# A change to a kernel

A Trainium2 kernel in raw Bass. Each change is traced through the code before it is run; then its result is given, and at the end why.

## The inputs

From the reference program:

~~~python
D_MODEL = 1024
BATCH = 1
SEQ = 1024
DEPTH = 1
DEC_BATCH = 1
DEC_SEQ = 32
PAST_LEN = 512
CHUNK = 64
HEAD_DIM = 64
FOX_HEADS = 8
SWA_HEADS = 8
SWA_KV_HEADS = 2
SWA_GROUP = SWA_HEADS // SWA_KV_HEADS
WINDOW = 128
WIN_CHUNKS = WINDOW // CHUNK
NUM_BUCKETS = 32
MAX_DISTANCE = 128
D_FF = 2816
CONV_W = 3
Q_BLOCK = 128
RMS_EPS = 1e-6
FORGET_BIAS_INIT = 3.0
FOX_W = FOX_HEADS * HEAD_DIM
SWA_W = SWA_HEADS * HEAD_DIM
SWA_KV_W = SWA_KV_HEADS * HEAD_DIM
IN_W = 3 * FOX_W + FOX_HEADS + SWA_W + 2 * SWA_KV_W + 2 * D_MODEL
SCALE = HEAD_DIM ** -0.5
kernel_name = 'hybrid_fox_swa_convffn_stream'
_drawn_inputs = setup_inputs
def setup_inputs(seed: int = 0) -> dict:
    key = jax.random.key(seed)
    ks = jax.random.split(key, 24)
    def nrm(k, shape, scale):
        return jax.random.normal(k, shape, jnp.float32) * scale
    return {
        'x_prompt': nrm(ks[0], (BATCH, SEQ, D_MODEL), 1.0),
        'x_sample': nrm(ks[1], (DEC_BATCH, DEC_SEQ, D_MODEL), 1.0),
        'cache_fox_k': nrm(ks[2], (DEPTH, DEC_BATCH, PAST_LEN, FOX_HEADS, HEAD_DIM), 1.0),
        'cache_fox_v': nrm(ks[3], (DEPTH, DEC_BATCH, PAST_LEN, FOX_HEADS, HEAD_DIM), 1.0),
        'cache_fox_logf': jax.nn.log_sigmoid(FORGET_BIAS_INIT + nrm(ks[4], (DEPTH, DEC_BATCH, PAST_LEN, FOX_HEADS), 1.0)),
        'cache_swa_k': nrm(ks[5], (DEPTH, DEC_BATCH, WINDOW, SWA_KV_HEADS, HEAD_DIM), 1.0),
        'cache_swa_v': nrm(ks[6], (DEPTH, DEC_BATCH, WINDOW, SWA_KV_HEADS, HEAD_DIM), 1.0),
        'state_ffn_conv': nrm(ks[7], (DEPTH, DEC_BATCH, CONV_W - 1, D_FF), 1.0),
        'rel_bias': nrm(ks[8], (NUM_BUCKETS, SWA_HEADS), 0.5),
        'norm_mix_pre': 1.0 + nrm(ks[9], (DEPTH, D_MODEL), 0.05),
        'norm_mix_post': 1.0 + nrm(ks[10], (DEPTH, D_MODEL), 0.05),
        'norm_ffn_pre': 1.0 + nrm(ks[11], (DEPTH, D_MODEL), 0.05),
        'norm_ffn_post': 1.0 + nrm(ks[12], (DEPTH, D_MODEL), 0.05),
        'w_in': nrm(ks[13], (DEPTH, D_MODEL, IN_W), D_MODEL ** -0.5),
        'fox_f_bias': FORGET_BIAS_INIT + nrm(ks[14], (DEPTH, FOX_HEADS), 0.5),
        'swa_sinks': nrm(ks[15], (DEPTH, SWA_HEADS), 0.5),
        'w_proj_fox': nrm(ks[16], (DEPTH, FOX_W, D_MODEL), FOX_W ** -0.5),
        'w_proj_swa': nrm(ks[17], (DEPTH, SWA_W, D_MODEL), SWA_W ** -0.5),
        'w_o': nrm(ks[18], (DEPTH, D_MODEL, D_MODEL), D_MODEL ** -0.5),
        'w_up': nrm(ks[19], (DEPTH, D_MODEL, 2 * D_FF), D_MODEL ** -0.5),
        'conv_w': nrm(ks[20], (DEPTH, CONV_W, D_FF), CONV_W ** -0.5),
        'conv_b': nrm(ks[21], (DEPTH, D_FF), 0.02),
        'w_down': nrm(ks[22], (DEPTH, D_FF, D_MODEL), D_FF ** -0.5),
    }
def setup_inputs(seed=0):
    import zlib
    import numpy as np
    out = dict(_drawn_inputs(seed))
    spreads = {}
    factors = {'swa_sinks': 8.0, 'conv_b': 4.812}
    for name, (base, spread) in spreads.items():
        noise = np.random.default_rng([zlib.crc32(name.encode()), seed]).standard_normal(out[name].shape)
        drawn = base * np.exp(spread * noise) if base else spread * noise
        out[name] = jnp.asarray(drawn.astype(out[name].dtype))
    for name, factor in factors.items():
        out[name] = (out[name] * factor).astype(out[name].dtype)
    return out
~~~

## The kernel

This version passes the check below. Parts that the changes do not touch are left out, as marked.

~~~python
import numpy as np
import concourse.bass as bass
from concourse import mybir
F32 = mybir.dt.float32
F32R = mybir.dt.float32r
ALU = mybir.AluOpType
ACT = mybir.ActivationFunctionType
AX = mybir.AxisListType
P = 128
D = 1024
KT = D // P
SEQ, DEC, PAST, WIN = 1024, 32, 512, 128
TOK = SEQ + DEC
NT = SEQ // P
# ... lines 15 to 19 left out
FT = FF // P
# ... lines 21 to 33 left out
SLABS = [("f", 0)]
# ... lines 35 to 49 left out
SLAB = {name: n for n, name in enumerate(SLABS)}
# ... lines 51 to 55 left out
S_WS, S_FFN = SLAB["ws", 0], len(SLABS)
NRAW, NSPL = 2, 3
HB = TOK // 2
CB = HB // 2
PLAIN = 3
PRODUCTS = ["P1", "P6", "P2", "P7", "P5", "P4", "P3"]
PLAIN_ORDER = [("u", 0, 0), ("u", 0, 1), ("v", 0, 0), ("v", 0, 1), ("u", 1, 0), ("v", 1, 0), ("u", 1, 1), ("v", 1, 1)]
# ... lines 63 to 69 stand in the diff
def split_tokens(c):
    return c * CH, (CH if c < 2 else CH2P), (0 if c < 2 else DEC)
def width(b, r):
    return SPAN * b + P * (r + 1)
def halves(b, r):
# ... lines 75 to 80 left out
def program(nc, x_prompt, x_sample, cache_fox_k, cache_fox_v, cache_fox_logf, cache_swa_k, cache_swa_v,
            state_ffn_conv, rel_bias, norm_mix_pre, norm_mix_post, norm_ffn_pre, norm_ffn_post, w_in,
            fox_f_bias, swa_sinks, w_proj_fox, w_proj_swa, w_o, w_up, conv_w, conv_b, w_down,
# ... lines 84 to 92 left out
    def place(name, shape, dt=F32, offset=None):
        size = 4 * int(np.prod(shape[1:]))
        o = at[0] if offset is None else offset
        if offset is None:
            at[0] += (size + 31) // 32 * 32
        return nc.alloc_sbuf_tensor_at(name, shape, dt, offset=o), o
# ... lines 99 to 108 left out
    raw, _ = place("raw", [P, NRAW, KT, P])
# ... lines 110 to 117 left out
    R3 = at[0]
    ot32, _ = place("ot32", [P, PAIRS, TOK], offset=R2)
    ktn, o2 = place("ktn", [P, TOK], offset=o_oth)
    vqn, o2 = place("vqn", [P, TOK], offset=o2 + 4 * TOK)
    rowsn, o2 = place("rowsn", [P, NT + 1, P], offset=o2 + 4 * TOK)
# ... lines 123 to 143 left out
    lsr, o2 = place("lsr", [HEADS, 5, TOK], offset=R3 + 16 * D)
    clt, o2 = place("clt", [HEADS, PAST], offset=o2 + 20 * TOK)
    assert o2 + 4 * PAST <= R3 + 44 * D
    cln, o2 = place("cln", [P, 4, HEADS], offset=R3 + 52 * D)
    cvn, o2 = place("cvn", [FT, 6, P], offset=o2 + 128)
    relb, o2 = place("relb", [32, HEADS], offset=o2 + 24 * P)
    oneh, o2 = place("oneh", [32, RELS], offset=o2 + 32)
    relt, o2 = place("relt", [HEADS, RELS], offset=o2 + 4 * RELS)
    ls0, o2 = place("ls0", [HEADS, TOK], offset=o2 + 4 * RELS)
    cum, o2 = place("cum", [HEADS, SEQ + SKEYS], offset=o2 + 4 * TOK)
# ... lines 154 to 157 left out
    fresh, o2 = place("fresh", [P, 512], offset=o_ssb)
    nsc, o2 = place("nsc", [P, 2, SKEYS], offset=o2 + 2048)
    qbd, o2 = place("qbd", [P, PAIRS, P], offset=o2 + 8 * SKEYS)
    ktc, o2 = place("ktc", [P, PAIRS, SKEYS], offset=o2 + 16 * P)
    pss, o2 = place("pss", [P, 2, SKEYS], offset=o2 + 16 * SKEYS)
    pts, o2 = place("pts", [P, 5, P], offset=o2 + 8 * SKEYS)
    assert o2 + 20 * P <= o_gst
    gm, o2 = place("gm", [P, 2, TOK], offset=o_ssb)
# ... lines 166 to 168 left out
    ptw_h, o2 = place("ptw_h", [P, 2, 512], F32R, offset=o_ssb + 32 * SPAN)
    ptw_l, o2 = place("ptw_l", [P, 2, 512], F32R, offset=o2 + 4096)
# ... lines 171 to 173 left out
    kwn, o2 = place("kwn", [P, 2, P], offset=o_oth + 8 * TOK)
    vwn, o2 = place("vwn", [P, 2, P], offset=o2 + 1024)
    kwt, o2 = place("kwt", [P, WKEYS], offset=o2 + 1024)
    bsw, o2 = place("bsw", [P, 2, WKEYS], offset=o2 + 4 * WKEYS)
    qg, o2 = place("qg", [P, P], offset=o2 + 8 * WKEYS)
    psw, o2 = place("psw", [P, 2, WKEYS], offset=o2 + 512)
    ptsw, o2 = place("ptsw", [P, 2, 2, P], offset=o2 + 8 * WKEYS)
    assert o2 + 16 * P <= R3
    m_h, _ = place("m_h", [P, KT, TOK], F32R, offset=R3)
    m_l, _ = place("m_l", [P, KT, TOK], F32R, offset=R3 + 4 * KT * TOK)
    wo = [place(f"wo{k}", [P, 2, D], F32R, offset=R1 + 8 * D * k)[0] for k in range(KT - 1)]
    o2 = R1 + 7 * 8 * D
# ... lines 186 to 188 left out
    assert o2 + 28 * CH <= R2 and CH <= 2 * SPAN
    wo_last_h, o2 = place("wo_last_h", [P, D], F32R, offset=R3 + 8 * KT * TOK)
    assert o2 + 4 * D <= nc.sbuf_usable_end
    wo_last_l = [place(f"wo_last_l{e}", [P, 512], F32R, offset=R1 + 7 * 8 * D + 2048 * e)[0] for e in range(2)]
    xt, o2 = place("xt", [P, 2, D], offset=R2)
    x1, o2 = place("x1", [P, 2, D], offset=o2 + 8 * D)
    h2n, o2 = place("h2n", [P, D], offset=o2 + 8 * D)
    junk2, o2 = place("junk2", [P, D], offset=o2 + 4 * D)
    g_post, o2 = place("g_post", [P, D], offset=o2 + 4 * D)
    g_ffn, o2 = place("g_ffn", [P, D], offset=o2 + 4 * D)
    assert o2 + 4 * D <= R3
    tb = []
    for i in range(3):
        o2 = R1 + 32 * HB * i
        tb.append((place(f"tb{i}_h", [P, 4, HB], F32R, offset=o2)[0], place(f"tb{i}_l", [P, 4, HB], F32R, offset=o2 + 16 * HB)[0],
                   place(f"tb{i}_f", [P, 4, HB], offset=o2 + 16 * HB)[0]))
    o_up = R1 + 96 * HB
    ws_h, o2 = place("ws_h", [P, 4, P], F32R, offset=o_up)
    ws_l, o2 = place("ws_l", [P, 4, P], F32R, offset=o2 + 2048)
    uext, o2 = place("uext", [P, 2, TOK + 4], offset=o2 + 2048)
    uv0, o2 = place("uv0", [P, TOK + GAP], offset=o2 + 8 * (TOK + 4))
    assert o2 + 4 * (TOK + GAP) <= R2
    uv1, o2 = place("uv1", [P, TOK + GAP], offset=R2)
    conv0, o2 = place("conv0", [P, TOK + GAP], offset=o2 + 4 * (TOK + 8))
    p1s, o2 = place("p1s", [P, HB], offset=o2 + 4 * (TOK + 8))
    u2s, o2 = place("u2s", [P, HB], offset=o2 + 4 * HB)
    u3s, o2 = place("u3s", [P, HB], offset=o2 + 4 * HB)
    t1f, o2 = place("t1f", [P, 4, HB], offset=o2 + 4 * HB)
    sw4, o_sw4 = place("sw4", [P, 4, 512], offset=o2 + 16 * HB)
    assert o_sw4 + 8192 <= R3
# ... lines 219 to 226 stand in the diff
        wd_h.append(ring_h[:, i].rearrange("p k c -> p (k c)") if i < NSPL else
                    place(f"wd{i}_h", [P, D], F32R, offset=o2)[0])
        wd_l.append(ring_l[:, i].rearrange("p k c -> p (k c)") if i < NSPL else
                    place(f"wd{i}_l", [P, D], F32R, offset=o2 + 4 * D)[0])
    yraw, o2 = place("yraw", [P, NY, 3 * P], offset=R1)
    yt_h, o2 = place("yt_h", [P, NY, 3 * P], F32R, offset=o2 + 12 * NY * P)
# ... lines 233 to 243 stand in the diff
    ident_in = sem("ident_in")
    gbc_in = sem("gbc_in")
    setup_in = sem("setup_in")
    raw_in = [sem(f"raw_in{i}") for i in range(NRAW)]
# ... lines 248 to 259 left out
    t_free = sem("t_free")
# ... lines 261 to 310 left out
    up_full = sem("up_full")
    up_act = sem("up_act")
    up_dve = sem("up_dve")
    w_high = sem("w_high")
    w_ready = sem("w_ready")
    sums_made = sem("sums_made")
    t_sum = [sem(f"t_sum{i}") for i in range(4)]
    t_hi = [sem(f"t_hi{i}") for i in range(4)]
    t_ready = [sem(f"t_ready{i}") for i in range(4)]
    y_done = sem("y_done")
    y_out = [sem("y_out0"), sem("y_out1")]
# ... lines 322 to 327 stand in the diff
    uext_zero = sem("uext_zero")
    down_full = sem("down_full")
    down_free = sem("down_free")
    fin_in = sem("fin_in")
    fin_sq = sem("fin_sq")
# ... lines 333 to 349 left out
        def link(self, ins):
            ins.then_inc(self.s, 1)
            self.v = self.v + 1
            self.eng.wait_ge(self.s, self.v)
# ... lines 354 to 369 left out
        return len(PLAIN_ORDER) * f + PLAIN_ORDER.index((kind_, t, c)) + 1
    def act_evicted(f, what, c):
        return len(PLAIN_ORDER) * PLAIN + 4 * (f - PLAIN) + dict(p1=0, c11=2)[what] + c + 1
    def dve_evicted(f, what, c):
        return 10 * (f - PLAIN) + 2 * ["u2", "u3", "c22", "c21", "c12"].index(what) + c + 1
# ... lines 375 to 381 stand in the diff
    def prompt_tiles(r):
        return [t for t in ROUNDS[r] if t < NT]
    def pieces(t, c):
        t0 = HB * t + CB * c
        if t0 + CB <= SEQ:
# ... lines 387 to 391 left out
    for n in range(S_FFN):
# ... lines 393 to 399 left out
    for n in range(S_FFN):
# ... lines 401 to 416 left out
        elif s in (-1, 3) or s > NU + 2:
# ... lines 418 to 458 left out
    SW_TI = [T_SWA + sum(sw_turns(i) for i in range(j)) + (j >= KW_STEP - 1) for j in range(len(SWU) + 1)]
    T_KW = SW_TI[KW_STEP - 1] - 1
    T_MIX = SW_TI[-1]
# ... lines 462 to 512 left out
    HALVES = 2 * (NT + 1)
# ... lines 514 to 518 left out
    with nc.Block() as block:
        def flat(slot):
            return slot.rearrange("p k c -> p (k c)")
        @block.sync
        def _(sp):
            def load(n, count_expr, dst, src):
                sp.wait_ge(slab_split, count_expr)
                sp.dma_start(dst, src).then_inc(raw_in[n % NRAW], 16)
            def slab_load(n):
                wait(sp, slab_split, n - NRAW + 1)
# ... lines 529 to 531 left out
                sp.dma_start(dst, src).then_inc(raw_in[n % NRAW], 16)
            for t in range(NT + 1):
                sp.dma_start(xin[0:rows(t), t, :], tok_rows(xp, xs, t)).then_inc(x_in[t], 16)
# ... lines 535 to 538 left out
            with nc.allow_non_contiguous_dma(reason="a few numbers"):
                sp.dma_start(smallf[0:HEADS, 0:1], fox_f_bias.rearrange("a h -> h a")).then_inc(forget_in, 16)
# ... lines 541 to 550 left out
            with nc.allow_non_contiguous_dma(reason="a few numbers"):
                for dst, src in loads:
                    sp.dma_start(dst, src).then_inc(setup_in, 16)
            assert SETUP == 16 * len(loads), len(loads)
            for n in range(3, S_FFN):
                slab_load(n)
            def up_load(f, j):
                n = S_FFN + 2 * f + j
                if f == 0:
                    sp.wait_ge(slab_split, n - NRAW + 1)
                elif f - 1 < PLAIN:
                    sp.wait_ge(slab_split, n - NRAW + 1)
                else:
# ... lines 564 to 576 stand in the diff
            def y_load(j):
                r, k = divmod(j, FT)
                s = j % NY
                if j < NY:
                    sp.wait_ge(up_full, product_done(FT - 1, "P7", 1))
                else:
                    sp.wait_ge(down_read, j - NY + 1)
                if r == 0:
                    sp.wait_ge(y_out[k % 2], 16 * (k // 2 + 1))
                t = prompt_tiles(r)
                sp.dma_start(yraw[:, s, 0:P * len(t)], d_y[k][:, P * t[0]:P * t[0] + P * len(t)]).then_inc(y_in[s], 16)
                if NT in ROUNDS[r]:
                    sp.dma_start(yraw[:, s, 2 * P:2 * P + DEC], d_y[k][:, SEQ + GAP:]).then_inc(y_in[s], 16)
            up_load(0, 0)
            up_load(0, 1)
            up_load(1, 0)
            up_load(1, 1)
            for f in range(FT):
                for j in range(2):
                    if f + 2 < FT:
# ... lines 597 to 608 stand in the diff
                down_load(j)
                if j == 10:
                    sp.wait_ge(up_full, UP_ALL)
                    sp.dma_start(g_fin[:, :], norm_ffn_post.to_broadcast([P, D])).then_inc(fin_in, 16)
                    for s in range(2):
                        sp.wait_ge(x1_out[s], 16 * (5 - s))
                    sp.dma_start(xlast[:, :], tok_rows(y_prompt[0], y_sample[0], NT - 1)).then_inc(x_last, 16)
            sp.wait_ge(misc_dve, MD_TAILS)
            for w in range(2):
                sp.dma_start(cv_p[0, 0, w].rearrange("(f r) -> f r", r=P), tlt[:, w, :]).then_inc(outs, 16)
                sp.dma_start(cv_s[0, 0, w].rearrange("(f r) -> f r", r=P), tlt[:, 2 + w, :]).then_inc(outs, 16)
            for e in range(2):
                cols_e = slice(512 * e, 512 * e + 512)
                sp.wait_ge(last_rows, e + 1)
                sp.dma_start(tok_rows(y_prompt[0], y_sample[0], NT - 1)[:, cols_e], acc[:, NT - 1, cols_e]).then_inc(outs, 16)
            sp.wait_ge(outs, 16 * 6)
            sp.wait_ge(outs_add, 16 * NT)
            sp.wait_ge(outs2, 64)
            sp.wait_ge(kv_out, 64 * (PAIRS + 1))
        def weight_block(f, name):
            n = S_FFN + 2 * f
            ru, rv = flat(raw[:, n % NRAW]), flat(raw[:, (n + 1) % NRAW])
# ... lines 631 to 640 left out
        def _(pool):
            order = Order(pool, pool_seq)
            order.link(nc.gpsimd.memset(zero, 0.0))
            order.link(nc.gpsimd.memset(power, -0.5))
            def split(src, high, low):
                order.link(nc.gpsimd.tensor_tensor(high, src, zero.to_broadcast(list(src.shape)), ALU.add))
                nc.gpsimd.tensor_tensor(low, src, high.bitcast(F32), ALU.subtract).then_inc(slab_split, 1)
# ... lines 648 to 664 left out
            for n in range(S_FFN):
                pool.wait_ge(raw_in[n % NRAW], 16 * (n // NRAW + 1))
                name, k = SLABS[n]
                if name != "wo":
                    if n >= NSPL:
                        pool.wait_ge(chunk_full, slab_end(S_WS if SLABS[n] == ("ws", 3) else n - NSPL))
                    if n == S_F:
                        high, src = ring_h[:, n, :, 0:FLOW], raw[:, n, :, 0:FLOW]
                        order.link(nc.gpsimd.tensor_tensor(high, src, zero.rearrange("p (k c) -> p k c", c=1)
                                                           .to_broadcast([P, KT, FLOW]), ALU.add))
                        nc.gpsimd.tensor_tensor(ring_h[:, n, :, FLOW:FLOW + HEADS], src[:, :, 0:HEADS],
                                                high[:, :, 0:HEADS].bitcast(F32), ALU.subtract).then_inc(slab_split, 1)
# ... lines 677 to 680 left out
                else:
                    pool.wait_ge(wo_high, k + 1)
                    if k == KT - 1:
                        for e in range(2):
                            pool.wait_ge(m_sum, 3 * KT - 3 + e)
                            cols_e = slice(512 * e, 512 * e + 512)
                            nc.gpsimd.tensor_tensor(wo_last_l[e][:, :], flat(raw[:, n % NRAW])[:, cols_e],
                                                    wo_last_h[:, cols_e].bitcast(F32), ALU.subtract
                                                    ).then_inc(slab_split if e else wo_half, 1)
                        continue
                    nc.gpsimd.tensor_tensor(wo[k][:, 1, :], flat(raw[:, n % NRAW]), wo[k][:, 0, :].bitcast(F32),
                                            ALU.subtract).then_inc(slab_split, 1)
            for t in range(NT + 1):
                mix_scales(t)
                if t % 2 and t // 2 < 2:
                    n = S_FFN + t // 2
                    pool.wait_ge(raw_in[n % NRAW], 16 * (n // NRAW + 1))
                    pool.wait_ge(chunk_full, CHUNKS)
                    ring_split(n)
            def plain_slabs(f):
                for j in range(2):
                    n = S_FFN + 2 * f + j
                    pool.wait_ge(raw_in[n % NRAW], 16 * (n // NRAW + 1))
                    if n - NSPL >= S_FFN:
                        g, i = divmod(n - NSPL - S_FFN, 2)
                        pool.wait_ge(up_full, plain_done(g, (6, 7)[i]))
# ... lines 707 to 718 stand in the diff
                    pool.wait_ge(raw_in[(n + i) % NRAW], 16 * ((n + i) // NRAW + 1))
                ru, rv = flat(raw[:, n % NRAW]), flat(raw[:, (n + 1) % NRAW])
                order.link(nc.gpsimd.tensor_tensor(sw4[:, 0, :], rv[:, 0:512], rv[:, 512:1024], ALU.add))
                order.link(nc.gpsimd.tensor_tensor(sw4[:, 1, :], sw4[:, 0, :], ru[:, 0:512], ALU.subtract))
                nc.gpsimd.tensor_tensor(sw4[:, 2, :], ru[:, 0:512], rv[:, 0:512], ALU.subtract)
                nc.gpsimd.tensor_tensor(sw4[:, 3, :], ru[:, 512:1024], sw4[:, 1, :], ALU.subtract).then_inc(sums_made, 1)
            def weight_lows(f):
                for i, name in enumerate(PRODUCTS):
                    pool.wait_ge(w_high, 7 * (f - PLAIN) + i + 1)
                    h, l, x = weight_block(f, name)
# ... lines 729 to 738 stand in the diff
            for f in range(PLAIN, FT):
                weight_sums(f)
                weight_lows(f)
            def add_rows(n):
                t = DOWN[n]
                pool.wait_ge(fin_norm, n + 1)
                pool.dma_start(tok_rows(y_prompt[0], y_sample[0], t), acc[0:rows(t), t, :], accum_op=ALU.add
# ... lines 746 to 749 left out
                pool.wait_ge(fin_eps, n + 1)
                nc.gpsimd.tensor_tensor(stat[0:r, 27 + t:28 + t], stat[0:r, 40 + t:41 + t], power[0:r, :], ALU.pow
                                        ).then_inc(scale_ready, 1)
            for s in range(2):
# ... lines 754 to 761 stand in the diff
                        final_scale(n)
                    if j == at_step + 4:
                        add_rows(n)
            for n in range(len(FINALS), NT + 1):
# ... lines 766 to 769 left out
        def _(pe):
# ... lines 771 to 778 left out
            def dense_chunk(n, c, k_tiles=KT, xh=ht_h, xl=ht_l, col=0, q=None):
                q = position(n, c) if q is None else q
# ... lines 781 to 783 left out
                wh = flat(ring_h[:, s]).rearrange("p (k c) -> p k c", k=k_tiles)
                wl = flat(ring_l[:, s]).rearrange("p (k c) -> p k c", k=k_tiles)
# ... lines 786 to 791 left out
            def transposes(blocks):
                b = tbank(ti[0])
                wait(pe, t_free, ti[0] - (3 if ti[0] < T_PRE else 1))
# ... lines 795 to 799 left out
            def dense_half(n, c, i):
                q = position(n, c)
                if i == 0:
                    pe.wait_ge(slab_split, n + 1)
                    pe.wait_ge(t_free, 6 * (c + 1))
# ... lines 805 to 810 left out
            def forget_dense(c):
                q = position(S_F, c)
                pe.wait_ge(slab_split, S_F + 1)
                pe.wait_ge(t_free, 6 * (c + 1))
# ... lines 815 to 834 left out
            pe.wait_ge(t_free, T_PRE)
# ... lines 836 to 873 left out
            def values(v):
# ... lines 875 to 878 left out
                pe.wait_ge(t_free, at_unit[2 * v + 1] + len(halves(b, 1)))
# ... lines 880 to 941 left out
            for g in range(2):
# ... lines 943 to 946 left out
                pe.wait_ge(t_free, T_SMP + 8 + 2 * g + 2)
# ... lines 948 to 983 left out
            def sw_values(j):
                g, qb = SWU[j]
                pe.wait_ge(t_free, SW_TI[j] + sw_turns(j))
# ... lines 987 to 1004 left out
            def sample_values():
                pe.wait_ge(t_free, SW_TI[SMP_J] + 2)
# ... lines 1007 to 1077 left out
            def plain_products(f):
                for i, (kind_, t, c) in enumerate(PLAIN_ORDER):
# ... lines 1080 to 1086 left out
                    if f == 0:
                        if i == 5:
                            mix_transposes(NT)
                        pe.wait_ge(t_free, T_MIX + (10 if t == 0 else 14 if c == 0 else HALVES))
# ... lines 1091 to 1098 left out
                    mm.then_inc(up_full, 1)
            def half_product(f, name, c, b, xh, xl, fresh_bank):
# ... lines 1101 to 1105 left out
                mm.then_inc(up_full, 1)
            def split_products(f):
# ... lines 1108 to 1111 left out
                if first:
                    pe.wait_ge(t_ready[2], 1)
# ... lines 1114 to 1122 left out
                if first:
                    pe.wait_ge(t_ready[3], 1)
# ... lines 1125 to 1127 left out
                if first:
                    pe.wait_ge(t_ready[1], 1)
# ... lines 1130 to 1135 left out
                if first:
                    pe.wait_ge(t_ready[0], 1)
# ... lines 1138 to 1170 left out
            for r in range(len(ROUNDS)):
                last = r == len(ROUNDS) - 1
                for q in range(FT + (LAG if last else 0)):
# ... lines 1174 to 1179 left out
                    for pos in range(3):
# ... lines 1181 to 1184 left out
                        if pos == 0:
                            pe.wait_ge(wd_ready, j + 1)
# ... lines 1187 to 1194 left out
        def _(act):
            order = Order(act, act_seq)
            cp = ACT.Copy
            def copy(out, in_, scale=1.0):
                return nc.scalar.activation(out, in_, cp, scale=scale)
            act.dma_start(gbc[:, :], norm_mix_pre.to_broadcast([P, D])).then_inc(gbc_in, 16)
# ... lines 1201 to 1212 left out
            def forget_lows(c):
                q = position(S_F, c)
                act.wait_ge(chunk_full, q + 1)
                copy(ls1[:, CH * c:CH * c + CH], bank[q % 3][FLOW:FLOW + HEADS, 0:CH]).then_inc(forget_low, 1)
# ... lines 1217 to 1235 left out
            def fold_low(v, w):
                act.wait_ge(pv_full, v + 1)
                wait(act, pv_free, v)
                copy(otmp[0:HD, 0:w], bank[7][HD:P, 0:w]).then_inc(pv_low, 1)
            def gate_store(i, c):
# ... lines 1241 to 1244 left out
                copy(gst[:, j % 2, :], bank[q % 3][:, 0:CH]).then_inc(freed_act, 1)
                act.wait_ge(freed_act, reads["act"][q + 1])
                act.dma_start(d_gate[i][:, CH * c:CH * c + CH], gst[:, j % 2, :]).then_inc(gate_out[j % 2], 16)
            def query_highs(n, c, q_out, h0, sample):
# ... lines 1249 to 1255 left out
                copy(q_out[HD:P, h0 + 1, t0:t0 + w], b[HD:P, 0:w], SCALE).then_inc(hi_done, 1)
# ... lines 1257 to 1283 left out
            def head_queries(p, h):
# ... lines 1285 to 1289 left out
                copy(qf[HD * h:HD * h + HD, h, :], q[HD * h:HD * h + HD, 0:SEQ], SCALE).then_inc(qhi, 1)
            def head_values(p, h):
                act.wait_ge(kv_rows, 2 * p + 2)
                wait(act, pv_full, (p - 1) * V_PAIR + V_PAIR // 2 * (h + 1))
                copy(vhl[:, :, h, 0:HD], rowsn[:, 0:NT, HD * h:HD * h + HD]).then_inc(vhi, 1)
            def out_high(i):
                act.wait_ge(pv_free, V_PAIR * (i + 1))
                copy(ot_h[:, i, 0:SEQ], ot32[:, i, 0:SEQ]).then_inc(ot_high, 1)
            def sw_out_high(i):
                act.wait_ge(pv_free, V_SW + (NT if i < 2 else len(SWU)))
                copy(ot_h[:, i, 0:SEQ], ot32[:, i, 0:SEQ]).then_inc(ot_high, 1)
# ... lines 1301 to 1433 left out
            for s in range(SW_STEPS):
                if s == NT - 1:
                    act.wait_ge(freed_dve, reads["dve"][slab_end(SLAB["sq", 3])])
                    copy(qs[:, PAIRS + 2, :], ktn[:, SEQ:TOK], SCALE)
                    copy(qs[:, PAIRS + 3, :], vqn[:, SEQ:TOK], SCALE).then_inc(hi_done, 1)
# ... lines 1439 to 1481 left out
            def merge_high(i):
                j, c = divmod(i, 3)
                act.wait_ge(m_sum, i + 1)
                copy(m_h[:, j, CH * c:CH * c + CH], merge_bank(i)[:, 0:CH]).then_inc(mh_done, 1)
            W_HIGHS = [1, 3, 5, 9, 12, 15, 18, 21]
            def out_weight_high(k):
                n = SLAB["wo", k]
                act.wait_ge(raw_in[n % NRAW], 16 * (n // NRAW + 1))
                high = wo_last_h[:, :] if k == KT - 1 else wo[k][:, 0, :]
                copy(high, flat(raw[:, n % NRAW])).then_inc(wo_high, 1)
# ... lines 1492 to 1511 left out
            act.dma_start(g_post[:, :], norm_mix_post.to_broadcast([P, D])).then_inc(g_in[0], 16)
            act.dma_start(xt[:, 0, :], tok_rows(xp, xs, 0)).then_inc(xt_in[0], 16)
            act.dma_start(g_ffn[:, :], norm_ffn_pre.to_broadcast([P, D])).then_inc(g_in[1], 16)
# ... lines 1515 to 1541 left out
            def plain_evict(f, i):
                kind_, t, c = PLAIN_ORDER[i]
                act.wait_ge(up_full, plain_done(f, i))
# ... lines 1545 to 1555 left out
            def weight_high(f, name):
                if name == "P1":
                    n = S_FFN + 2 * f
                    act.wait_ge(raw_in[n % NRAW], 16 * (n // NRAW + 1))
                if name == "P6":
                    act.wait_ge(sums_made, f - PLAIN + 1)
                if name == "P4":
                    n = S_FFN + 2 * f + 1
                    act.wait_ge(raw_in[n % NRAW], 16 * (n // NRAW + 1))
                if f > PLAIN:
                    act.wait_ge(up_full, product_done(f - 1, name, 1))
                else:
                    act.wait_ge(up_full, dict(P1=plain_done(PLAIN - 2, 7), P2=plain_done(PLAIN - 2, 7),
# ... lines 1569 to 1572 left out
                copy(h, x).then_inc(w_high, 1)
            def token_high(i):
                act.wait_ge(t_sum[i], 1)
                if i == 1:
                    act.wait_ge(up_full, plain_done(PLAIN - 1, 7))
                    copy(m_h[:, 0:4, HB:TOK], t1f[:, :, :]).then_inc(t_hi[i], 1)
                else:
                    g = {2: 0, 3: 1, 0: 2}[i]
                    copy(tb[g][0][:, :, :], tb[g][2][:, :, :]).then_inc(t_hi[i], 1)
            def p1_out(f, c):
                act.wait_ge(up_full, product_done(f, "P1", c))
                if f > PLAIN:
                    act.wait_ge(up_dve, dve_evicted(f - 1, "c21", c))
                copy(p1s[:, CB * c:CB * c + CB], bank[c][:, 0:CB]).then_inc(up_act, 1)
            def c11_out(f, c):
                act.wait_ge(up_full, product_done(f, "P2", c))
                if c == 0:
                    u_free(f)
                copy(uext[:, f % 2, GAP + CB * c:GAP + CB * c + CB], bank[c][:, 0:CB]).then_inc(up_act, 1)
            def y_high(j):
                s = j % NY
                r = j // FT
                act.wait_ge(y_in[s], y_landed(j))
                if j >= NY:
                    act.wait_ge(down_read, j - NY + 1)
                w = P * len(prompt_tiles(r))
                if NT in ROUNDS[r]:
# ... lines 1600 to 1607 stand in the diff
                    act.wait_ge(up_full, product_done(FT - 1, "P2", 1))
                elif j == 3:
                    act.wait_ge(w_ready, blocks_made(FT - 1, "P3"))
                elif j < 6:
# ... lines 1612 to 1618 stand in the diff
                for i in range(len(PLAIN_ORDER)):
                    plain_evict(f, i)
                    if f == 0 and i == 4:
                        mix_high(NT)
                    if f == 1 and i == 1:
# ... lines 1624 to 1664 left out
            act.wait_ge(up_full, UP_ALL)
            def final_square(n):
# ... lines 1667 to 1670 left out
                if t == NT:
                    copy(junk3[0:DEC, :], acc[DEC:2 * DEC, NT, :]).then_inc(fin_fold, 1)
# ... lines 1673 to 1697 left out
        def _(dve):
            order = Order(dve, dve_seq)
# ... lines 1700 to 1704 left out
            def lows(i, outs):
                dve.wait_ge(t_high, HIGHS[i + 1])
                o, b, h = outs(tbank(i))
                V.tensor_tensor(o, b, h.bitcast(F32), ALU.subtract).then_inc(t_free, 1)
# ... lines 1709 to 1717 left out
            def forget_chunk(c):
# ... lines 1719 to 1721 left out
                V.scalar_tensor_tensor(ls0[:, CH * c:CH * c + CH], bank[q % 3][0:HEADS, 0:CH], smallf[0:HEADS, 0:1],
                                       ls1[:, CH * c:CH * c + CH], ALU.add, ALU.add).then_inc(freed_dve, 1)
# ... lines 1724 to 1747 left out
            V.tensor_scalar(lsr[:, 2, :], lsr[:, 1, :], 1.0, None, ALU.add).then_inc(misc_dve, 1)
# ... lines 1749 to 1771 left out
            V.tensor_tensor_scan(cum[:, SEQ + PAST:], ones[:, 0:DEC], lsr[:, 0, SEQ:TOK],
                                 cum[:, SEQ + PAST - 1:SEQ + PAST], ALU.mult, ALU.subtract).then_inc(misc_dve, 1)
# ... lines 1774 to 1784 left out
            def stage_rows(dst, i0):
                for i, (t, m) in enumerate(((0, 4), (4, 4), (8, 1))):
                    dve.wait_ge(t_full, i0 + i + 1)
                    r = rows(t)
                    V.tensor_copy(dst[0:r, t:t + m, :],
                                  tbank(i0 + i)[0:r, 0:P * m].rearrange("p (t c) -> p t c", c=P)).then_inc(t_free, 1)
                dve.wait_ge(t_free, i0 + 3)
# ... lines 1792 to 1804 left out
            def head_query_lows(p, h):
# ... lines 1806 to 1809 left out
                V.scalar_tensor_tensor(qf[lo_rows, h, :], q[hi_rows, 0:SEQ], SCALE, qf[hi_rows, h, :].bitcast(F32),
                                       ALU.mult, ALU.subtract).then_inc(kq_ready, 1)
            def head_value_lows(p, h):
                f = 2 * p + h
                dve.wait_ge(vhi, f + 1)
                V.tensor_tensor(vhl[:, :, h, HD:P], rowsn[:, 0:NT, HD * h:HD * h + HD],
                                vhl[:, :, h, 0:HD].bitcast(F32), ALU.subtract).then_inc(v_ready, 1)
# ... lines 1817 to 1831 left out
            for p in range(PAIRS):
                for s in range(NU + 4 if p == LAST else NU):
# ... lines 1834 to 1867 left out
                    if g >= 4 and g % 2 == 0:
# ... lines 1869 to 1873 left out
                        V.tensor_tensor(ot32[a:a + HD, pv, SPAN * b:SPAN * b + SPAN], bank[7][0:HD, 0:SPAN],
                                        otmp[0:HD, 0:SPAN], ALU.add).then_inc(pv_free, 1)
# ... lines 1876 to 1905 left out
            for i in range(8):
                dve.wait_ge(t_full, T_SMP + i + 1)
                o, w = (0, PAST) if i % 2 == 0 else (PAST, DEC)
                V.tensor_copy(ktc[:, i // 2, o:o + w], tbank(T_SMP + i)[:, 0:w]).then_inc(t_free, 1)
            dve.wait_ge(t_free, T_SMP + 8)
# ... lines 1911 to 1934 left out
            for g in range(2):
# ... lines 1936 to 1941 left out
                V.tensor_copy(pts[:, 0:4, :], tbank(i)[:, :].rearrange("p (k c) -> p k c", c=P)).then_inc(t_free, 1)
                dve.wait_ge(t_full, i + 2)
                V.tensor_copy(pts[0:DEC, 4, :], tbank(i + 1)[0:DEC, 0:P]).then_inc(t_free, 1)
# ... lines 1945 to 1973 left out
            def sw_maxima(j):
# ... lines 1975 to 1992 left out
                V.tensor_tensor(att[:, 16 + a:20 + a], smallf[:, 8 + 4 * g:12 + 4 * g], att[:, 44:48],
                                ALU.subtract).then_inc(mx_ready, 1)
# ... lines 1995 to 2025 left out
            def sample_queries():
                dve.wait_ge(t_full, T_KW + 1)
                V.tensor_copy(kwt[:, :], tbank(T_KW)[:, 0:WKEYS]).then_inc(t_free, 1)
# ... lines 2029 to 2036 left out
            def sample_maxima():
# ... lines 2038 to 2048 left out
                V.tensor_tensor(att[:, 6:8], smallf[:, 16:18], att[:, 0:2], ALU.subtract).then_inc(mx_ready, 1)
# ... lines 2050 to 2057 left out
            def sample_probabilities():
                for g in range(2):
# ... lines 2060 to 2062 left out
                    V.tensor_copy(ptsw[0:DEC, g, 1, :], tbank(i)[0:DEC, P:2 * P]).then_inc(t_free, 1)
# ... lines 2064 to 2116 left out
            for i in range(3 * KT):
# ... lines 2118 to 2127 left out
                V.tensor_tensor(b, b, fox2[i % 4][:, :], ALU.add).then_inc(m_sum, 1)
# ... lines 2129 to 2137 left out
            for t in range(NT + 1):
                r = rows(t)
                dve.wait_ge(mix_sq, 3 * t + 2)
                V.tensor_tensor(stat[0:r, 2:3], stat[0:r, 0:1], stat[0:r, 1:2], ALU.add).then_inc(mix_mean, 1)
# ... lines 2142 to 2149 left out
                V.tensor_tensor(x1[0:r, t % 2, :], x1[0:r, t % 2, :], xt[0:r, t % 2, :], ALU.add).then_inc(x1_ready, 1)
# ... lines 2151 to 2161 left out
            dve.wait_ge(up_full, 1)
# ... lines 2163 to 2166 left out
            def conv_taps(f, taps):
                x, o = uext[:, f % 2], conv[f % 2]
                W2 = TOK + GAP
                if 0 in taps:
# ... lines 2171 to 2175 left out
                    link(V.tensor_scalar(o[:, :], x[:, 0:W2], cwt[:, 0, f:f + 1], cwt[:, 3, f:f + 1], ALU.mult, ALU.add))
                for w in (1, 2):
                    if w in taps:
                        link(V.scalar_tensor_tensor(o[:, :], x[:, w:w + W2], cwt[:, w, f:f + 1], o[:, :], ALU.mult, ALU.add))
# ... lines 2180 to 2188 left out
            def first_tokens():
                link(V.tensor_tensor(t1f[:, :, :], m_h[:, 0:4, HB:TOK].bitcast(F32), m_h[:, 0:4, 0:HB].bitcast(F32),
                                     ALU.subtract))
                link(V.tensor_tensor(t1f[:, :, :], t1f[:, :, :], m_l[:, 0:4, HB:TOK].bitcast(F32), ALU.add))
                V.tensor_tensor(t1f[:, :, :], t1f[:, :, :], m_l[:, 0:4, 0:HB].bitcast(F32), ALU.subtract
                                ).then_inc(t_sum[1], 1)
                dve.wait_ge(t_sum[1], 1)
                t2 = tb[0][2][:, :, :]
                link(V.tensor_tensor(t2, m_h[:, 4:8, HB:TOK].bitcast(F32), t1f[:, :, :], ALU.subtract))
                V.tensor_tensor(t2, t2, m_l[:, 4:8, HB:TOK].bitcast(F32), ALU.add).then_inc(t_sum[2], 1)
            def last_tokens():
                t4 = tb[2][2][:, :, :]
# ... lines 2201 to 2206 stand in the diff
                    V.tensor_tensor(m_l[:, 0:4, HB:TOK], t1f[:, :, :], m_h[:, 0:4, HB:TOK].bitcast(F32), ALU.subtract
                                    ).then_inc(t_ready[i], 1)
                else:
                    g = {2: 0, 3: 1, 0: 2}[i]
                    V.tensor_tensor(tb[g][1][:, :, :], tb[g][2][:, :, :], tb[g][0][:, :, :].bitcast(F32), ALU.subtract
                                    ).then_inc(t_ready[i], 1)
            def u_sum(f, what, c):
                dve.wait_ge(up_full, product_done(f, dict(u2="P6", u3="P7")[what], c))
# ... lines 2215 to 2218 left out
                V.tensor_tensor((u2s if what == "u2" else u3s)[:, sl], bank[2 + c][:, 0:CB], p1s[:, sl], ALU.add
                                ).then_inc(up_dve, 1)
            def out_sum(f, what, c):
                name, b, x, t = dict(c22=("P5", 4, u3s, 1), c21=("P4", 2, p1s, 0), c12=("P3", 4, u2s, 1))[what]
                dve.wait_ge(up_full, product_done(f, name, c))
# ... lines 2224 to 2226 left out
                for o, i, w in pieces(t, c):
                    dst = uext[:, f % 2, GAP + o:GAP + o + w] if what == "c12" else uv[f % 2][:, o:o + w]
                    ins = V.tensor_tensor(dst, bank[b + c][:, i:i + w], x[:, CB * c + i:CB * c + i + w], ALU.add)
                ins.then_inc(up_dve, 1)
            def y_low(j):
                s = j % NY
# ... lines 2233 to 2235 left out
                if NT in ROUNDS[r]:
                    V.tensor_tensor(ysm[:, s, DEC:2 * DEC], yraw[:, s, 2 * P:2 * P + DEC], ysm[:, s, 0:DEC].bitcast(F32),
                                    ALU.subtract)
                V.tensor_tensor(yt_l[:, s, 0:w], yraw[:, s, 0:w], yt_h[:, s, 0:w].bitcast(F32), ALU.subtract
                                ).then_inc(yt_ready, 1)
            first_tokens()
            last_tokens()
# ... lines 2243 to 2248 stand in the diff
            gated(1)
            for f in range(PLAIN, FT):
                conv_taps(f - 1, (0, 1))
                u_sum(f, "u2", 0)
                u_sum(f, "u2", 1)
# ... lines 2254 to 2269 left out
            def down_out(n):
                t = DOWN[n]
                r = down_rows(t)
                for e in range(2):
                    i = 2 * n + e
                    dve.wait_ge(down_full, i + 1)
                    V.tensor_copy(acc[0:r, t, 512 * e:512 * e + 512], bank[(6 + i) % 8][0:r, :]).then_inc(down_free, 1)
            def final_rows(n):
# ... lines 2278 to 2280 left out
                V.scalar_tensor_tensor(acc[0:r, t, :], acc[0:r, t, :], stat[0:r, 27 + t:28 + t], g_fin[0:r, :],
                                       ALU.mult, ALU.mult).then_inc(fin_norm, 1)
            def fold():
                dve.wait_ge(fin_fold, 1)
                V.tensor_tensor(acc[0:DEC, NT, :], acc[0:DEC, NT, :], junk3[0:DEC, :], ALU.add).then_inc(fin_folded, 1)
            for j in range(4, N_STEPS):
                y_low(j)
# ... lines 2288 to 2294 stand in the diff
                    for n in range(3 * r, 3 * r + 3):
                        down_out(n)
                    if r == 0:
                        dve.wait_ge(fin_in, 16)
# ... lines 2299 to 2310 left out
            for e in range(2):
                half = acc[:, t, 512 * e:512 * e + 512]
                link(V.scalar_tensor_tensor(half, half, stat[:, 27 + t:28 + t], g_fin[:, 512 * e:512 * e + 512],
                                            ALU.mult, ALU.mult))
                V.tensor_tensor(half, half, xlast[:, 512 * e:512 * e + 512], ALU.add).then_inc(last_rows, 1)
# ... lines 2316 to 2352 left out
~~~

## The check

Each version is built for the chip and then run in the instruction-level simulator with its race detector on. The run must end, and the outputs must be finite and agree with the reference within bounds. A version can fail by a data race, a semaphore race, a deadlock, NaN or inf, wrong values, a read of memory that it has not written, or a refusal by the build. The simulator fills memory that was never written with NaN and refuses most reads of bytes that still belong to an earlier tile.

## Change 1, to the kernel above

~~~diff
--- before.py
+++ after.py
@@ -63,7 +63,7 @@
 GAP = 2
 ROUNDS = [[NT, 0, 1], [2, 3, 4], [5, 6, 7]]
 LAG = 2
-NW, NY = 8, 6
+NW, NY, NWR = 8, 6, 4
 assert CB % 2 == 0 and HB < SEQ < HB + CB + CB
 assert S_FFN % NSPL == 0
 CONST_W = P + 2 * SPAN + DEC
@@ -219,8 +219,8 @@
     conv1, o2 = place("conv1", [P, TOK + GAP], offset=R3 + 8 * KT * TOK)
     assert o2 + 4 * (TOK + GAP) <= nc.sbuf_usable_end
     uv, conv = [uv0, uv1], [conv0, conv1]
-    acc, o2 = place("acc", [P, NT + 1, D], offset=o_up)
-    assert o2 + 4 * D * (NT + 1) <= o_sw4
+    acc, o2 = place("acc", [P, NT + 1, D], offset=R3 + 30 * D)
+    assert o2 + 4 * D * (NT + 1) <= R3 + 8 * KT * TOK
     wd_h, wd_l = [], []
     for i in range(NW):
         o2 = [o_sw4, R1 + 64 * HB, R1 + 64 * HB + 8 * D, R3, R3 + 8 * D][i - NSPL]
@@ -233,11 +233,13 @@
     yt_l, o2 = place("yt_l", [P, NY, 3 * P], F32R, offset=o2 + 12 * NY * P)
     ysm, o2 = place("ysm", [P, NY, 2 * DEC], F32R, offset=o2 + 12 * NY * P)
     assert o2 + 8 * NY * DEC <= R1 + 64 * HB
-    g_fin, o2 = place("g_fin", [P, D], offset=R3 + 4 * KT * TOK)
+    g_fin, o2 = place("g_fin", [P, D], offset=R3 + 16 * D)
     junk3, o2 = place("junk3", [P, D], offset=o2 + 4 * D)
     tlt, o2 = place("tlt", [FT, 4, P], offset=o2 + 4 * D)
     xlast, o2 = place("xlast", [P, D], offset=o2 + 16 * P)
-    assert o2 + 4 * D <= R3 + 8 * KT * TOK
+    assert o2 + 4 * D <= R3 + 4 * KT * TOK
+    wraw = [raw[:, (S_FFN + i) % NRAW].rearrange("p k c -> p (k c)") for i in range(NRAW)]
+    wraw += [t1f.ap().rearrange("p k c -> p (k c)")[:, D * i:D * i + D] for i in range(2)]
     bank = [nc.alloc_psum_tensor(f"bank{i}", [P, 512], F32) for i in range(8)]
     ident = cst[:, 0:P]
     sem = nc.alloc_semaphore
@@ -322,6 +324,7 @@
     y_in = [sem(f"y_in{i}") for i in range(NY)]
     yt_high = sem("yt_high")
     yt_ready = sem("yt_ready")
+    wd_in = [sem(f"wd_in{i}") for i in range(NWR)]
     wd_high = sem("wd_high")
     wd_ready = sem("wd_ready")
     down_read = sem("down_read")
@@ -375,7 +378,6 @@
     def blocks_made(f, name):
         return 7 * (f - PLAIN) + PRODUCTS.index(name) + 1
     N_STEPS = FT * len(ROUNDS)
-    N_DOWN = S_FFN + 2 * FT
     def y_landed(j):
         s = j % NY
         return sum(32 if NT in ROUNDS[i // FT] else 16 for i in range(s, j + 1, NY))
@@ -564,13 +566,14 @@
                     sp.wait_ge(w_ready, blocks_made(f - 1, ("P2", "P4")[j]))
                 sp.dma_start(raw[:, n % NRAW], cols(wup, j * FF + f * P)).then_inc(raw_in[n % NRAW], 16)
             def down_load(j):
-                n = N_DOWN + j
                 if j < NRAW:
                     sp.wait_ge(w_ready, blocks_made(FT - 1, ("P2", "P4")[j]))
+                elif j < NWR:
+                    sp.wait_ge(t_ready[1], 1)
                 else:
-                    sp.wait_ge(wd_ready, j - NRAW + 1)
+                    sp.wait_ge(wd_ready, j - NWR + 1)
                 k = j % FT
-                sp.dma_start(flat(raw[:, n % NRAW]), w_down[0][P * k:P * k + P, :]).then_inc(raw_in[n % NRAW], 16)
+                sp.dma_start(wraw[j % NWR], w_down[0][P * k:P * k + P, :]).then_inc(wd_in[j % NWR], 16)
             def y_store(f):
                 sp.wait_ge(y_done, f + 1)
                 sp.dma_start(d_y[f], conv[f % 2][:, :]).then_inc(y_out[f % 2], 16)
@@ -597,12 +600,11 @@
                         up_load(f + 2, j)
                     elif f + 2 == FT:
                         down_load(j)
+                        down_load(j + NRAW)
                     if j == 0 and f >= 1:
                         y_store(f - 1)
             for j in range(4):
                 y_load(j)
-            for j in range(2, 4):
-                down_load(j)
             y_store(FT - 1)
             for j in range(4, N_STEPS):
                 y_load(j)
@@ -707,12 +709,6 @@
                     else:
                         pool.wait_ge(chunk_full, CHUNKS)
                     ring_split(n)
-            def token_sum():
-                t3 = tb[1][2][:, :, :]
-                for o, a, b, op in ((t3, m_h[:, 4:8, HB:TOK], m_h[:, 0:4, HB:TOK], ALU.subtract),
-                                    (t3, t3, m_l[:, 4:8, HB:TOK], ALU.add)):
-                    order.link(nc.gpsimd.tensor_tensor(o, a if a is t3 else a.bitcast(F32), b.bitcast(F32), op))
-                nc.gpsimd.tensor_tensor(t3, t3, m_l[:, 0:4, HB:TOK].bitcast(F32), ALU.subtract).then_inc(t_sum[3], 1)
             def weight_sums(f):
                 n = S_FFN + 2 * f
                 for i in range(2):
@@ -729,10 +725,6 @@
                     nc.gpsimd.tensor_tensor(l, x, h.bitcast(F32), ALU.subtract).then_inc(w_ready, 1)
             for f in range(1, PLAIN):
                 plain_slabs(f)
-                if f == 1:
-                    pool.wait_ge(t_free, T_MIX + HALVES)
-                    pool.wait_ge(up_full, 1)
-                    token_sum()
             pool.wait_ge(h_rows, H_PRE + NT + 1)
             pool.wait_ge(mix_sq, 3 * (NT + 1))
             pool.wait_ge(uext_zero, 1)
@@ -754,8 +746,7 @@
                 pool.wait_ge(x1_out[s], 16 * (5 - s))
             for j in range(N_STEPS):
                 pool.wait_ge(wd_high, j + 1)
-                n = N_DOWN + j
-                nc.gpsimd.tensor_tensor(wd_l[j % NW][:, :], flat(raw[:, n % NRAW]), wd_h[j % NW][:, :].bitcast(F32),
+                nc.gpsimd.tensor_tensor(wd_l[j % NW][:, :], wraw[j % NWR], wd_h[j % NW][:, :].bitcast(F32),
                                         ALU.subtract).then_inc(wd_ready, 1)
                 for n, at_step in FINALS.items():
                     if j == at_step + 1:
@@ -1600,8 +1591,7 @@
                     copy(ysm[:, s, 0:DEC], yraw[:, s, 2 * P:2 * P + DEC])
                 copy(yt_h[:, s, 0:w], yraw[:, s, 0:w]).then_inc(yt_high, 1)
             def down_high(j):
-                n = N_DOWN + j
-                act.wait_ge(raw_in[n % NRAW], 16 * (n // NRAW + 1))
+                act.wait_ge(wd_in[j % NWR], 16 * (j // NWR + 1))
                 if j >= NW:
                     act.wait_ge(down_read, j - NW + 1)
                 elif j == 0:
@@ -1612,7 +1602,7 @@
                     act.wait_ge(up_full, product_done(FT - 1, "P4", 1))
                 else:
                     act.wait_ge(up_full, UP_ALL)
-                copy(wd_h[j % NW][:, :], flat(raw[:, n % NRAW])).then_inc(wd_high, 1)
+                copy(wd_h[j % NW][:, :], wraw[j % NWR]).then_inc(wd_high, 1)
             for s in range(2):
                 act.wait_ge(x1_out[s], 16 * (5 - s))
             for f in range(PLAIN):
@@ -2201,6 +2191,11 @@
                 dve.wait_ge(t_sum[2], 1)
                 link(V.tensor_tensor(t4, m_h[:, 4:8, 0:HB].bitcast(F32), tb[0][2][:, :, :], ALU.subtract))
                 V.tensor_tensor(t4, t4, m_l[:, 4:8, 0:HB].bitcast(F32), ALU.add).then_inc(t_sum[0], 1)
+            def other_tokens():
+                t3 = tb[1][2][:, :, :]
+                link(V.tensor_tensor(t3, m_h[:, 4:8, HB:TOK].bitcast(F32), m_h[:, 0:4, HB:TOK].bitcast(F32), ALU.subtract))
+                link(V.tensor_tensor(t3, t3, m_l[:, 4:8, HB:TOK].bitcast(F32), ALU.add))
+                V.tensor_tensor(t3, t3, m_l[:, 0:4, HB:TOK].bitcast(F32), ALU.subtract).then_inc(t_sum[3], 1)
             def token_low(i):
                 dve.wait_ge(t_hi[i], 1)
                 if i == 1:
@@ -2243,6 +2238,7 @@
             conv_taps(0, (0, 1, 2))
             token_low(2)
             token_low(0)
+            other_tokens()
             gated(0)
             conv_taps(1, (0, 1, 2))
             token_low(3)
@@ -2288,7 +2284,7 @@
                 if j == 14:
                     dve.wait_ge(misc_pe, MP_TAILS)
                     V.tensor_copy(tlt[:, :, :], bank[5][0:FT, :].rearrange("p (k c) -> p k c", c=P)).then_inc(misc_dve, 1)
-                if j in (FT + 3, 2 * FT + 3):
+                if j in (FT + 1, 2 * FT + 1):
                     r = j // FT - 1
                     for s in range(2):
                         dve.wait_ge(y_out[s], 16 * (FT // 2))
~~~

### Trace

1. The diff, hunk by hunk.
 - `NWR = 4` is added.
 - `acc` moves from `o_up` to `R3 + 30 * D`.
 - `g_fin`, `junk3`, `tlt` and `xlast` move to start at `R3 + 16 * D`. `wraw` names two `raw` slots and two pieces of `t1f`.
 - Four semaphores `wd_in` are added and `N_DOWN` goes.
 - `down_load` gets new waits, targets and semaphores. `down_load(j + NRAW)` moves into the f = 20 trips.
 - Pool loses `token_sum` and its waits on `t_free` and `up_full`.
 - The Pool low and the ACT high of the down weights read `wraw`.
 - DVE gains `other_tokens` between `token_low(0)` and `gated(0)`.
 - The evictions at `FT + 3` and `2 * FT + 3` move to `FT + 1` and `2 * FT + 1`.

2. Space above R3. TOK = 1056, so `8 * KT * TOK` = 67584. `acc` spans 30720 to 30720 + 9·4096 = 67584, exactly up to `conv1`, and the assert holds with equality. `wd6` and `wd7` take 0 to 16384. `g_fin` spans 16384 to 20480, `junk3` to 24576, `tlt` (2048 bytes) to 26624, and `xlast` to 30720, which is below 33792. Nothing overlaps among the new residents.

3. Do the new residents overwrite `m_h` or `m_l` too early? `down_out` writes `acc` after `dve.wait_ge(down_full, i + 1)`. That matmul follows every up product on PE, and the Trainium skill's TensorE page states that matmuls start and complete in program order. `g_fin` and `xlast` are loaded after `sp.wait_ge(up_full, UP_ALL)`. ACT waits `UP_ALL` before `final_square`, which concerns `junk3`. `tlt` is written at j = 14, after `y_low(14)`, whose high waited `down_read` 9, so PE is already in the down phase. All are ordered.

4. Shape of `wraw`. `t1f` holds 4·528 = 2112 floats per partition, and the pieces are [0:1024] and [1024:2048]. Both fit and are F32, like `raw`. For slots 0 and 1 the old index was (S_FFN + 44 + j) % 2, and the new one is (S_FFN + i) % 2 with i = j % 4 for j = 0 and 1: the same slots.

5. Is `t1f` free at `down_load(2)` and `down_load(3)`? Its readers are the `t2` subtraction (linked), `token_high(1)` on ACT (`t_hi[1]`) and `token_low(1)` on DVE, which increments `t_ready[1]` after waiting for `t_hi[1]`. The load waits `t_ready[1]` ≥ 1. PE waits for the same count on the first split f, so it arrives long before f = 20. `acc` no longer lies over `t1f`, so round 0 evictions cannot hit a weight still being staged.

6. Ring counts. Load j ≥ 4 waits `wd_ready` ≥ j − 3, which is the low of j − 4. Trips: j = 4 waits 1, j = 30 waits 27, j = 65 waits 62. ACT waits `wd_in[j % 4]` ≥ 16·(j//4 + 1): for j = 4 that is 32 on slot 0, for j = 65 it is 272 on slot 1. Each low follows its high, and the high follows the full DMA count, so only one DMA per semaphore is in flight. That follows the DMA page's advice of one semaphore per in-flight slot.

7. SP order. At f = 20, j = 0 the queue holds `down_load(0)`, `down_load(2)`, `y_store(19)`; at j = 1, `down_load(1)`, `down_load(3)`. The loads of `raw` wait for the same `w_ready` counts as before, and the added ones wait on something already true. The main loop starts at j = 4 with loads 0 to 3 issued, so none is missing or doubled.

8. `other_tokens` computes the removed formula with the same operands: `m_h` 4:8 minus `m_h` 0:4, plus `m_l` 4:8, minus `m_l` 0:4. Its in-place steps are linked. All operands start at partition 0, so the quadrant hang does not arise. `t3` lies over old `wo` bytes; DVE passed `dve.wait_ge(up_full, 1)` earlier, after PE's reads of `wo`. The `m_h` and `m_l` halves it reads are among those `first_tokens` already read on DVE.

9. Can `token_high(1)` overwrite `m_h[:, 0:4, HB:TOK]` while `other_tokens` reads it? Its printed waits are `t_sum[1]` and `plain_done(PLAIN - 1, 7)`. Formerly Pool's sum preceded `plain_slabs(2)`, which fed that count; this path is gone. One remaining path is ACT running `token_high(3)`, which waits `t_sum[3]`, before `token_high(1)`. Those call sites are left out. DVE places `token_low(3)` before `gated(1)` and the split loop, and no `token_low(1)` is printed up to there, which agrees with the order 3 before 1. The printed lines show no race.

10. Can DVE and ACT wait on each other? `t_sum[3]` now needs the f = 0 evictions, `t_hi[2]` and `t_hi[0]`. ACT would have to call `token_high(3)` before `token_high(0)` for a cycle. The DVE order of lows is 2, 0, 3. ACT's calls are not printed, and nothing printed shows the reverse order.

11. Lost Pool waits. Pool's next writes to reused space are `sw4`, at R2 + 23296 to R2 + 31488, over `junk2`, `g_post` and `g_ffn`. Pool still waits `h_rows`, `mix_sq` and `uext_zero` before `weight_sums`, which cover the normalisation rows that used those tables. `weight_lows` still waits `w_high`. This closes.

12. Eviction at j = 23 and j = 45. `LAG` = 2 delays the positions only in the last round, so round 0's last tile ends at step 21. DVE has run `y_low(23)`, so PE has its tokens for step 23. Round 0 evictions use banks 6, 7, 0, 1, 2, 3, and round 1 starts on 4, 5. If position 1 waits for banks 6 and 7, `down_out(0)` supplies them from counts 1 and 2, which are already reached. `down_full` 5 and 6 then need only step 21, so no later `y_low` is required. The same holds at j = 45 for round 1, whose last tile ends at step 43. The `y_out` waits of 176 are met because `y_store(FT - 1)` is issued before loop j = 4.

13. Weighing. Counts, spaces and reused bytes close on printed lines. The riskiest new access is the DVE read of `m_h[:, 0:4, HB:TOK]`, held against ACT by `t_sum[3]` through `act.wait_ge(t_sum[i], 1)` in `token_high(3)`, whose place is unprinted. The second risk is the earlier eviction, met by the last step of the round itself. The forecast is a pass.

Verdict before the run: it passes the check (chance of passing: 80 in 100).

### Result

The version passed the check. It also gave the right result on a Trainium2 chip.

## Why change 1 passed

A near version failed with a data race:

~~~text
RaceCondition: Single-core race (core 0)
READ(raw_58) without proper synchronization with prior op WRITE(raw_58) that updates wd_in0 to 16, but this READ only waited on wd_in0 >= 0. The prior op is SDMA packets on HWDGE queue of SP (qSPDynamicHW) engines 0,1,2,3,4,5,6,7,8,9,10,11,12,13,14,15 (#139 on engine 0).
Prior Instruction I-437 :  SP DMACopy wait:S[w_ready]>=129 out=[dt.float32@raw_58_set:[[2048, 128], [1, 1024]]] in=[dt.float32@in_w_down_set:[[1024, 128], [1, 1024]]] queue=qSPDynamicHW mode=Copy oob_is_err=True cce_op=AluOpType.bypass single_packet=False ant_dge_precooked=True  update:S[wd_in0]+=16
[cut]
~~~

From that version to this one:

~~~diff
--- before.py
+++ after.py
@@ -239,5 +239,5 @@
     xlast, o2 = place("xlast", [P, D], offset=o2 + 16 * P)
     assert o2 + 4 * D <= R3 + 4 * KT * TOK
-    wraw = [raw[:, i].rearrange("p k c -> p (k c)") for i in range(NRAW)]
+    wraw = [raw[:, (S_FFN + i) % NRAW].rearrange("p k c -> p (k c)") for i in range(NRAW)]
     wraw += [t1f.ap().rearrange("p k c -> p (k c)")[:, D * i:D * i + D] for i in range(2)]
     bank = [nc.alloc_psum_tensor(f"bank{i}", [P, 512], F32) for i in range(8)]
~~~

The risky place is the handover of the two `raw` slots from the last up block to `w_down`. Up load n uses `raw[:, n % NRAW]`, with n = S_FFN + 2f + j. `down_load(0)` waits only for `blocks_made(FT - 1, "P2")` = 7·18 + 2 + 1 = 129, which frees the u slot. `down_load(1)` waits for "P4", 7·18 + 5 + 1 = 132, which frees the v slot. Load 0 must therefore land in slot S_FFN % 2, as `wraw = [raw[:, (S_FFN + i) % NRAW]...` makes it.

The near version used `raw[:, i]`. The two forms differ only if S_FFN is odd. `SLABS` is partly left out, but the differing results of the two versions imply that it is. Load 0 then overwrote the v slot while the later P4 block still needed it. The message agrees with this: I-437 writes `raw_58` after `S[w_ready]>=129` and updates `wd_in0`, and a reader has waited only for `wd_in0 >= 0`. The reader is not named. It is likely the ACT high of the last v weights for P4, which waits on `raw_in`, or the Pool low, which waits on `w_high`; neither waits on `wd_in0`. `down_high(0)` itself waits for `wd_in[0]` at 16.

The deciding rule comes from the code and the message: the slot written must be the one that the awaited count frees.

The trace in hindsight. The forecast was right. Step 4 decided it: it matched the old and new slot indices for j = 0 and 1, and step 7 added that the `w_ready` counts are unchanged. Neither said which count frees which slot, and step 13 ranked other accesses as riskier.
Step 10 is false in "ACT would have to call `token_high(3)` before `token_high(0)` for a cycle": DVE also passes `token_low(2)` first, so calling 3 before 2 would close a cycle too.
Steps 9 and 10 rest on unprinted ACT call sites, and step 12 on a PE schedule that is printed only in part. The pass settles those doubts for the simulator, with no race and no deadlock. On the chip the run shows only a right result.

To carry over. When a change gives ring slots new names for a later phase, match each load's slot, including the parity of the base index, to the exact slot that its awaited count frees.
